# A change to a kernel

A Trainium2 kernel in Tile for eight cores. Each change is traced through the code before it is run; then its result is given, and at the end why.

## The inputs

From the reference program:

~~~python
D_MODEL = 2048
BATCH = 1
SEQ = 256
DEPTH = 1
A_HEAD_DIM = 128
A_WIDTH = D_MODEL // 2
A_HEADS = A_WIDTH // A_HEAD_DIM
A_CHUNK = 64
B_HEAD_DIM = 128
B_WIDTH = D_MODEL // 2
B_HEADS = B_WIDTH // B_HEAD_DIM
Q_BLOCK = 128
D_FF = -(-(8 * D_MODEL) // (3 * 256)) * 256
N_IN = 4 * A_WIDTH + 3 * B_WIDTH + B_HEADS + 2 * D_MODEL
RMS_EPS = 1e-6
CHUNK = 64
N_META = 16
D_RWKV = 1024
RWKV_HEAD = 64
N_RWKV_HEADS = D_RWKV // RWKV_HEAD
D_DECAY_LORA = 64
D_AAA_LORA = 64
D_CONV = 1024
CONV_GROUP = 64
CONV_WIDTH = 3
LNX_EPS = 64e-5
RW_COLS = 4 * D_RWKV + D_DECAY_LORA + D_AAA_LORA
CV_COLS = 4 * D_CONV
IN_COLS = RW_COLS + CV_COLS
D_MIX = D_RWKV + D_CONV
_drawn_inputs = setup_float32
def setup_float32(seed=0):
    out = dict(first_inputs(seed))
    for name, value in second_inputs(seed + 1).items():
        if name != "x":
            out[name + "_2"] = value
    return out
def setup_float32(seed=0):
    import zlib
    import numpy as np
    out = dict(_drawn_inputs(seed))
    spreads = {}
    factors = {'hgrn_norm_w': 4.455,
     'norm_mix_post': 2.983,
     'norm_ffn_pre': 3.057,
     'norm_ffn_post': 13.102,
     'w_lora_up_2': 5.448,
     'a0_2': 7.629,
     'k_k_2': 200.0,
     'k_a_2': 5.451,
     'lnx_g_2': 19.465,
     'lnx_b_2': 200.0,
     'b_fox_f': 5.033}
    for name, (base, spread) in spreads.items():
        noise = np.random.default_rng([zlib.crc32(name.encode()), seed]).standard_normal(out[name].shape)
        drawn = base * np.exp(spread * noise) if base else spread * noise
        out[name] = __import__('jax').numpy.asarray(drawn.astype(out[name].dtype))
    for name, factor in factors.items():
        out[name] = (out[name] * factor).astype(out[name].dtype)
    return out
def setup_inputs():
    return {k: jnp.asarray(v).astype(jnp.bfloat16) for k, v in setup_float32(0).items()}
~~~

## The kernel

This version passes the check below. Parts that the changes do not touch are left out, as marked.

~~~python
import numpy as np
import ml_dtypes
import concourse.bass as bass
from concourse import mybir
bf = mybir.dt.bfloat16
f32 = mybir.dt.float32
AF = mybir.ActivationFunctionType
OP = mybir.AluOpType
AX = mybir.AxisListType
G = [list(range(8))]
EPS = 1e-6
LNX_EPS = 64e-5
DEC = float(np.exp(-0.5))
def input_shard_spec():
    A = ("core_a", "core_b", "hbm")
    return {
        "w_up_a": (None, None, A),
        "w_up_b": (None, None, A),
        "w_o": (None, None, A),
        "w_ffn_down": (None, None, A),
        "w_out_2": (None, None, A),
        "b_fox_f": (None, A),
# ... lines 23 to 37 left out
def _consts():
    p = np.arange(128)[:, None]
    c = np.arange(128)[None, :]
    ident = (p == c).astype(np.float32)
    ones = np.ones((128, 128), np.float32)
    bones = (p // 64 == c // 64).astype(np.float32)
    pi, cj = p % 64, c % 64
    t64 = np.arange(64)[None, :]
    same = p // 64 == c // 64
    pk = (pi <= t64).astype(np.float32)
    m = (same & (pi < cj)).astype(np.float32)
    pb = (pi <= t64).astype(np.float32)
    score = np.concatenate([pk, m, pb], 1)
    t0u = -((p // 2 == c // 2) & (p < c)).astype(np.float32)
    t0l = -((p // 2 == c // 2) & (p > c)).astype(np.float32)
    lev = []
    for b in (2, 4, 8, 16, 32):
        lev.append(-((p // (2 * b) == c // (2 * b)) & ((p // b) % 2 == 1) & ((c // b) % 2 == 0)).astype(np.float32))
    center = ident - bones / 64
    first = np.concatenate([ident, ones, bones], 1)
    second = np.concatenate([score, t0u, t0l] + lev + [center], 1)
    diag16 = ((p // 16 == c // 16) & (p <= c)).astype(np.int16)
    return (first.astype(ml_dtypes.bfloat16), second.astype(ml_dtypes.bfloat16), diag16)
def kernel(tc, ins, outs):
    nc = tc.nc
    V, S, T, PL, SY = nc.vector, nc.scalar, nc.tensor, nc.gpsimd, nc.sync
    c1, c2, c3 = _consts()
    c1_d, c2_d, c3_d = nc.inline_tensor(c1, "const_a"), nc.inline_tensor(c2, "const_b"), nc.inline_tensor(c3, "const_c")
    pid = nc.partition_id()
    def act(out, in_, func, **kw):
        return S.activation(out, in_, func, **kw)
    def hold(dma, trig):
        tc.add_manual_dep(dma.ins, trig.ins.name, mybir.DependencyInfo(mybir.DependencyClass.Sync, mybir.DependencyReason.DATA), reason="load")
    def group(*dsts, stream=None):
        kw = {} if stream is None else dict(stream=stream)
        return tc.collective(replica_groups=G, shared_outs=list(dsts), sems=len(dsts), **kw)
    def send(cc, i, dst, src, to="S p R f"):
        n = cc.remote_dma_broadcast_einops(dst, src, remote_sem=cc.sems[i], repeat="R p f -> " + to)
        cc.wait_inc(cc.sems[i], n, acquire=[dst])
        return cc.last_trigger
    turn = [0]
    def exchange(dst, src):
        turn[0] ^= 1
        with group(dst, stream="ab"[turn[0]]) as cc:
            return send(cc, 0, dst, src)
    with tc.sbuf_pool(name="sb", bufs=1) as SB, tc.psum_pool(name="pp", bufs=1) as PP:
        R0, R1, R2 = 0, 45120, 45120 + 24576
        RT = R2 + 45056
        RM = RT + 4 * 8192 + 8704
        KO = RM + 28672
        cur = {}
        def at(name, shape, dt, off):
            return SB.tile(shape, dt, name=name, offset=off)
        def bump(region, name, shape, dt):
            sz = int(np.prod(shape[1:])) * (2 if dt == bf or dt == mybir.dt.int16 else 4)
            sz = (sz + 31) // 32 * 32
            base, lim = {"RM": (RM, KO), "KO": (KO, 212832), "B2": (R1, RT), "HG": (R2 + 32768, RT), "T1": (RM + 12288, KO), "B3": (RM, KO), "FB": (RT + 24576, RT + 32768)}[region]
            o = cur.get(region, base)
            assert o + sz <= lim, (name, region, o + sz - lim)
            cur[region] = o + sz
            return SB.tile(shape, dt, name=name, offset=o)
        ring = {"ps": (0, 1, 2, 3, 4), "pj": (5, 6, 7)}
        nxt = {}
        def bank(tag):
            if tag[0] == "b":
                return tag
            nxt[tag] = (nxt.get(tag, -1) + 1) % len(ring[tag])
            return "b%d" % ring[tag][nxt[tag]]
        def ps(name="ps", tag="ps"):
            return PP.tile([128, 512], f32, name=name, tag=bank(tag), bufs=1)
        def psb(name="psb", tag="ps"):
            return PP.tile([128, 1024], bf, name=name, tag=bank(tag), bufs=1)
# ... lines 110 to 119 left out
        ca = bump("KO", "ca", [128, 384], bf)
        cb = bump("KO", "cb", [128, 256 + 8 * 128], bf)
        cd = bump("KO", "cd", [128, 128], mybir.dt.int16)
        ident, ones, bones = ca[:, 0:128], ca[:, 128:256], ca[:, 256:384]
        S.preload_act_table_set("natural_log_exp_and_others")
        S.dma_start(out=ca[:], in_=c1_d[:])
        S.dma_start(out=cd[:], in_=c3_d[:])
# ... lines 127 to 132 left out
        def vec(name, src, n):
            nonlocal nrow
            (S if nrow < 51 else PL).dma_start(out=(prow1 if nrow < 51 else prow)[nrow : nrow + n, :], in_=src)
            rows[name] = nrow
            nrow += n
# ... lines 138 to 150 left out
        vec("gino", r16(ins["norm_in_g_2"][0, bass.ds(pid_s * 256, 256)]), 2)
        for i, nm in enumerate("rkvg"):
            vec("mu" + nm, r16(ins["mu_shift_2"][0, bass.ds(pid_s * 128 + i * 1024, 128)]), 1)
        vec("mul", r16(ins["mu_shift_2"][0, 4096:4224]), 1)
        for nm in ("w0", "a0", "k_k", "k_a", "lnx_g", "lnx_b"):
            vec(nm, ins[nm + "_2"][:, :], 1)
        vec("r_k", ins["r_k_2"][0].rearrange("(a h) k -> a (h k)", a=1), 1)
        vec("cw", ins["conv_w_2"][0], 3)
        assert nrow <= 128
        bfox = bump("KO", "bfox", [128, 1], bf)
        PL.dma_start(out=bfox[:], in_=ins["b_fox_f"][0:1, 0:1].broadcast_to([128, 1]))
        gf = bump("KO", "gf", [128, 256], bf)
        PL.dma_start(out=gf[:], in_=ins["norm_f_g_2"][None, :].broadcast_to([128, 256]))
# ... lines 164 to 168 left out
        A_ORD = (1, 0, 2, 3)
        def load_a(j):
            SY.dma_start(out=wa[:, :, j, :], in_=kp(win[:, bass.ds(pid * 128 + A_ORD[j] * 1024, 128)]))
        def load_b(j):
            SY.dma_start(out=wb[:, :, j * 128 : j * 128 + 128], in_=kp(win[:, bass.ds(pid * 128 + 4096 + j * 1024, 128)]))
# ... lines 174 to 189 left out
        def load_wf(c, trig, q):
            half, nk, width, off = q % 2, (8, 4)[c], (256, 448)[c], (0, 256)[c]
            k0 = q // 2 * nk
            src = wfi[k0 * 128 : (k0 + nk) * 128, bass.ds(pid * 704 + half * 5632 + off, width)]
            hold(SY.dma_start(out=wfc[c][:, k0 : k0 + nk, half * width : half * width + width], in_=kp(src)), trig)
        ra = bump("KO", "ra", [128, 5 * 192], bf)
        ke, be, ve = (bump("KO", n, [128, 640], bf) for n in ("ke", "be", "ve"))
        rmask = bump("KO", "rmask", [128, 5, 64], f32)
        onesf = bump("KO", "onesf", [128, 256], f32)
        V.memset(onesf[:], 1.0)
        for t in (ra, ke, be, ve):
            PL.memset(t[:], 0.0)
        PL.memset(rmask[:], 1.0)
        PL.memset(rmask[:, :, 0:1], 0.0)
        pvp = psb()
        pv = bump("KO", "pv", [128, 128], f32)
        pv1 = bump("KO", "pv1", [128, 64], f32)
        T.transpose(pvp[:, 0:64], prow1[:], ident[0:64, 0:64])
        V.tensor_copy(pv1[:], pvp[:, 0:64])
        def col(name, i=0):
            return (pv1 if rows[name] < 51 else pv)[:, rows[name] + i : rows[name] + i + 1]
        def rsq(out, in_, scale, eps, bias=0.0):
            t = bump_tmp(in_)
            act(t, in_, AF.Ln, scale=scale, bias=eps_ap(eps))
            act(out, t, AF.Exp, scale=-0.5, bias=bias if bias == 0.0 else eps_ap(bias))
        epst = {}
        def eps_ap(v):
            if v not in epst:
                t = bump("KO", "eps%d" % len(epst), [128, 1], f32)
                V.memset(t[:], v)
                epst[v] = t
            return epst[v][:]
        lnt = [bump("KO", "lnt%d" % i, [128, 272], f32) for i in range(2)]
        lni = [0]
        def bump_tmp(in_):
            lni[0] ^= 1
            return lnt[lni[0]][0 : in_.shape[0], 0 : in_.shape[-1]]
        sq = at("sq", [128, 16, 256], bf, RT + 24576)
        pS = ps()
        for kt in range(16):
            V.tensor_scalar(h[:, kt, :], xT[:, kt, :], col("wpre", kt), None, OP.mult)
        for q in range(4):
            k = slice(4 * q, 4 * q + 4)
# ... lines 233 to 235 left out
        Sx = bump("KO", "Sx", [128, 256], f32)
        S.copy(Sx[:], pS[:, 0:256])
        r0 = bump("KO", "r0", [128, 256], f32)
        rsq(r0[:], pS[:, 0:256], 1.0 / 2048, EPS)
        lb = bump("KO", "lb", [128, 3], f32)
        V.tensor_tensor(lb[:, 2:3], col("lb", 1), col("lb", 0), OP.subtract)
        act(lb[:, 2:3], lb[:, 2:3], AF.Exp)
        V.tensor_scalar(lb[:, 2:3], lb[:, 2:3], 1.0, None, OP.add)
        V.reciprocal(lb[:, 0:1], lb[:, 2:3])
        V.tensor_scalar(lb[:, 1:2], lb[:, 0:1], -1.0, 1.0, OP.mult, OP.add)
        def m(name, w=256, dt=f32, n=128):
            return bump("RM", name, [n, w], dt)
        def hg(name, w=256, dt=f32):
            return bump("HG", name, [128, w], dt)
        def proj(w_of, out, N=256, rhs=h):
            for kt in range(16):
                T.matmul(out, w_of(kt), rhs[:, kt, 0:N], start=kt == 0, stop=kt == 15)
        def sigm(out, z, w, L):
            act(L, z, AF.Exp, scale=-1.0)
            act(L, L, AF.Ln, bias=1.0)
            act(out, L, AF.Exp, scale=-1.0)
        pz = ps(tag="pj")
        proj(lambda kt: wa[:, kt, 0, :], pz[:, 0:256])
# ... lines 259 to 295 left out
        U = m("U", 256)
        PL.memset(U[:], 1.0)
        PL.affine_select(out=U[:], in_=U[:], pattern=[[1, 256]], compare_op=OP.is_ge, fill=0.0, base=0, channel_multiplier=-1)
# ... lines 299 to 347 left out
        P = m("P", 384, bf)
# ... lines 349 to 475 left out
        def first_px(i):
            for kt in range(16):
                T.matmul(pxp[:, i * 256 : i * 256 + 256], wfc[0][:, kt, i * 256 : i * 256 + 128], xw2[:, kt, :], start=kt == 0, stop=kt == 15)
            S.copy(px0[:, i * 256 : i * 256 + 256], pxp[:, i * 256 : i * 256 + 256])
        first_px(0)
        def tail(pz, xo_, wpost, wnext_o, e_dst, rtag, TB, KB, before, mid):
# ... lines 482 to 485 left out
            with group(e_dst[:, 0], e_dst[:, 1], rows8[:], stream="b") as cc:
# ... lines 487 to 508 left out
                trg = send(cc, 2, rows8[:], row[:], "S (R p) f")
            V.tensor_scalar(zw[:, 256:512], pz[1][:, 0:256], col(wpost, 1), None, OP.mult)
            mid(0)
            pa, pb2 = ps(), ps()
# ... lines 513 to 519 left out
        def tail_rr(r16_, pb2, Sprev, rtag, KB):
            r = bump(KB, "r" + rtag, [128, 256], f32)
            S.copy(r[:], r16_[:])
            Sn = bump(KB, "S" + rtag, [128, 256], f32)
            V.tensor_tensor(Sn[:], r[:], pb2[:, 256:512], OP.mult)
            V.scalar_tensor_tensor(Sn[:], pb2[:, 0:256], 2.0, Sn[:], OP.mult, OP.add)
            V.tensor_tensor(Sn[:], Sn[:], r[:], OP.mult)
            V.tensor_tensor(Sn[:], Sn[:], Sprev[:], OP.add)
            rr = bump(KB, "rr" + rtag, [128, 256], f32)
            rsq(rr[:], Sn[:], 1.0 / 2048, EPS)
            return r, rr, Sn
        wn1 = bump("KO", "wn1", [128, 10], f32)
        for j in range(2):
            V.tensor_tensor(wn1[:, j : j + 1], col("wmp", j), col("w2o", j), OP.mult)
            V.tensor_tensor(wn1[:, 2 + j : 3 + j], col("wmp", j), col("gino", j), OP.mult)
            V.tensor_tensor(wn1[:, 4 + j : 5 + j], col("wfp", j), col("gino", j), OP.mult)
        pzz = [ps(), ps()]
        for j in range(2):
# ... lines 538 to 543 left out
        def ffn0(j):
            for i in range(2):
                for r in range(8):
                    T.matmul(pj0[:, i * 256 : i * 256 + 256], wfc[0][:, 2 * r + j, i * 256 : i * 256 + 128], ezw[:, j, r, :], start=i + j + r == 0, stop=j == 1 and r == 7, skip_group_check=True)
# ... lines 548 to 554 left out
        def bc(ap, n):
            return ap.unsqueeze(1).broadcast_to([128, n, 256])
# ... lines 557 to 570 left out
        def load_wd(rs, trig):
            for r in rs:
                hold(SY.dma_start(out=wd[:, r, :, :], in_=wdn[r * 704 : r * 704 + 640, :].rearrange("(j p) c -> p j c", p=128)), trig)
# ... lines 574 to 577 left out
        def load2(i, trig):
            src = wq[:, 4096:4224] if i == 0 else wq[:, bass.ds(pid * 128 + order[i], 128)]
            hold(SY.dma_start(out=w2i[:, :, i * 128 : i * 128 + 128], in_=kp(src)), trig)
        ktord = [2 * r + j for j in range(2) for r in range(8)]
        def ffn_mm(out, w_of, rhs):
            for n, kt in enumerate(ktord):
                T.matmul(out, w_of(kt), rhs(kt), start=n == 0, stop=n == 15)
# ... lines 585 to 590 left out
        cur["RM"] = RM
        eact = [bump("RM", "eact%d" % j, [128 if j < 5 else 64, 8, 256], bf) for j in range(6)]
        gbuf = [bump("FB", "gb%d" % i, [128, 256], f32) for i in range(2)]
        ubuf = [bump("FB", "ub%d" % i, [128, 256], f32) for i in range(2)]
# ... lines 595 to 598 left out
        for j in range(6):
            pj = ps(tag="pj") if j else pj0
            n = 128 if j < 5 else 64
            g_, u_, a_ = gbuf[j % 2], ubuf[j % 2], abuf[j]
            c, o_ = (0, j * 128) if j < 2 else (1, j * 128 - 256)
            wc, n_ = wfc[c], (256, 448)[c]
            rhs = lambda kt: h2[:, kt, :]
            if j == 0:
                pass
            elif j < 5:
                ffn_mm(pj[:, 0:256], lambda kt: wc[:, kt, o_ : o_ + 128], rhs)
                ffn_mm(pj[:, 256:512], lambda kt: wc[:, kt, n_ + o_ : n_ + o_ + 128], rhs)
                pg_, pu_ = pj[:, 0:256], pj[:, 256:512]
            else:
                ffn_mm(pj[:, 0:256], lambda kt: wf5[:, kt, :], rhs)
                pg_, pu_ = pj[0:64, 0:256], pj[64:128, 0:256]
# ... lines 615 to 622 left out
            if j < 5:
                V.tensor_tensor(u_[0:n], pu_, rr1[0:n], OP.mult)
            else:
                S.copy(u_[0:64], pu_)
                V.tensor_tensor(u_[0:64], u_[0:64], rr1[0:64], OP.mult)
            V.tensor_tensor(a_[0:n], g_[0:n], u_[0:n], OP.mult)
            trg = exchange(eact[j][:], a_[0:n])
            if j == 5:
                zg = bump("FB", "zg", [128, 512], bf)
                x1g = at("x1g", [128, 8, 2, 256], bf, RT)
                for i in range(2):
                    js = slice(i * 256, i * 256 + 256)
                    V.tensor_scalar(zg[:, js], x1o[:, js], col("gino", i), None, OP.mult)
                exchange(x1g[:].rearrange("p r j t -> p r (j t)"), zg[:])
        tc.keep_in_program_order(S.preload_act_table_set("natural_log_exp_and_others"))
        pfd = [ps(), ps()]
        for j in range(6):
            for jo in range(2):
                for r in range(8):
                    w_ = wd[:, r, j, jo * 128 : jo * 128 + 128] if j < 5 else wd5[:, r, jo * 128 : jo * 128 + 128]
                    T.matmul(pfd[jo][:, 0:256], w_, eact[j][:, r, :], start=j + r == 0, stop=j == 5 and r == 7)
        def w(name, width=320, dt=f32, n=128):
            sz = width * (2 if dt == bf else 4) + 32
            return bump("B2" if cur.get("B2", R1) + sz <= RT else "B3", name, [n, width], dt)
        ef = at("ef", [128, 2, 8, 256], bf, RT + 8192)
        pxs, pz2 = [w("pxs%d" % i, 272) for i in range(2)], []
        pxp2 = [None, None]
        def second_px(i, part):
            if part == 0:
                pxp2[i] = ps(tag="pj")
            p = pxp2[i]
            for kt in range(8 * part, 8 * part + 8):
                T.matmul(p[:, 16:272], w2i[:, kt, i * 128 : i * 128 + 128], x1g[:, kt // 2, kt % 2, :], start=kt == 0, stop=False, skip_group_check=True)
            for kt in range(8 * part, 8 * part + 8):
                T.matmul(p[:, 0:16], w2i[:, kt, i * 128 : i * 128 + 128], mh[:, kt, :], start=False, stop=kt == 15, skip_group_check=True)
            if part:
                S.copy(pxs[i][:], p[:, 0:272])
        def second_z(i, j):
            if j == 0:
                pz2.append(ps(tag="pj"))
            for r in range(8):
                T.matmul(pz2[i][:, 0:256], w2i[:, 2 * r + j, i * 128 : i * 128 + 128], ef[:, j, r, :], start=j + r == 0, stop=j == 1 and r == 7)
        r2b, zw2, trg, pst2 = tail(pfd, x1o[:], "wfp", lambda j: wn1[:, 4 + j : 5 + j], ef, "2", "B2", "B2", lambda: (second_px(0, 0), second_px(0, 1)), lambda j: (second_px(1, 0) if j == 0 else None, second_z(0, j)))
        for i in (2, 3):
            load2(i, trg)
        hold(SY.dma_start(out=cb[:], in_=c2_d[:]), trg)
        for i in (4, 6, 7, 8, 5):
            load2(i, trg)
        hold(SY.dma_start(out=wo2[:], in_=kp(ins["w_out_2"][0])), trg)
        second_px(1, 1)
        for j in range(2):
            second_z(1, j)
        raws = {}
        for nm in "lkrvg":
            raws[nm] = w("raw" + nm, 273)
            PL.memset(raws[nm][:, 0:1], 0.0)
        om = w("om", 5)
        for i, nm in enumerate(("mul", "muk", "mur", "muv", "mug")):
            V.tensor_scalar(om[:, i : i + 1], col(nm), -1.0, 1.0, OP.mult, OP.add)
        oka = w("oka", 1)
        V.tensor_scalar(oka[:], col("k_a"), -1.0, 1.0, OP.mult, OP.add)
        sw, sa = w("sw"), w("sa", 272)
        kx, rx, vx = w("kx"), w("rx"), w("vx")
        kkr, bb = w("kkr"), w("bb")
        for t in (sw, kx, rx, vx, kkr, bb):
            PL.memset(t[:, 0:48], 0.0)
        D = slice(48, 320)
        RL = slice(64, 320)
        R3 = w("R3", 272)
        PL.memset(R3[:, 0:16], 1.0)
        Wsh = w("Wsh", 325)
        Ws3 = Wsh[:].rearrange("p (c t) -> p c t", c=5)
# ... lines 695 to 697 left out
        x1gv = x1g[:].rearrange("p r j t -> p j r t")
        def h3_part(e, j, q):
            k = slice(4 * q, 4 * q + 4)
            e.tensor_tensor(h3v[:, j, k, 16:272], ef[:, j, k, :], bc(r2b[:], 4), OP.mult)
            e.tensor_tensor(h3v[:, j, k, 16:272], h3v[:, j, k, 16:272], x1gv[:, j, k, :], OP.add)
        PL.tensor_copy(h3[:, :, 0:16], mh[:])
        h3_part(PL, 1, 0)
        h3_part(PL, 1, 1)
        me = tc.manual_schedule(engines={mybir.EngineType.DVE, mybir.EngineType.Activation})
        me.__enter__()
        S2 = w("S2", 256)
        V.tensor_tensor(S2[:], r2b[:], pst2[:, 256:512], OP.mult)
        V.scalar_tensor_tensor(S2[:], pst2[:, 0:256], 2.0, S2[:], OP.mult, OP.add)
        V.tensor_tensor(S2[:], S2[:], r2b[:], OP.mult)
        V.tensor_tensor(S2[:], S2[:], S1[:], OP.add)
        rsq(R3[:, 16:272], S2[:], 1.0 / 2048, EPS)
        tz = [w("tz%d" % i, 256) for i in range(2)]
        def shift(nm, i, raw, out):
            V.tensor_scalar(out, raw[:, 1:273], om[:, i : i + 1], None, OP.mult)
            V.scalar_tensor_tensor(out, raw[:, 0:272], col("mu" + nm), out, OP.mult, OP.add)
        def both(i):
            V.tensor_tensor(tz[i][:], pz2[i][:, 0:256], r2b[:], OP.mult)
            V.tensor_tensor(pxs[i][:, 16:272], pxs[i][:, 16:272], tz[i][:], OP.add)
        both(0)
        V.tensor_tensor(raws["l"][:, 1:273], pxs[0][:], R3[:], OP.mult)
        lo, lob = w("lo", 272), w("lob", 272, bf)
        shift("l", 0, raws["l"], lo[:])
        V.tensor_scalar(lo[0:64], lo[0:64], -20.0, None, OP.max)
        V.tensor_copy(lob[64:128, :], lo[64:128, :])
        act(lo[0:64], lo[0:64], AF.Exp, scale=-2.0)
        act(lo[0:64], lo[0:64], AF.Ln, bias=1.0)
        act(lo[0:64], lo[0:64], AF.Exp, scale=-1.0)
        h3_part(V, 0, 0)
        V.tensor_scalar(lob[0:64, :], lo[0:64], 2.0, -1.0, OP.mult, OP.add)
        pwa = [ps(), ps()]
        T.matmul(pwa[0][:, 0:272], wl[0:64, :], lob[0:64, :], start=True, stop=True)
        T.matmul(pwa[1][:, 0:272], wl[64:128, :], lob[64:128, :], start=True, stop=True)
        both(1)
        V.tensor_scalar(sw[:, D], pwa[0][:, 0:272], col("w0"), -40.0, OP.add, OP.max)
        V.tensor_scalar(sa[:], pwa[1][:, 0:272], col("a0"), -40.0, OP.add, OP.max)
        act(sw[:, D], sw[:, D], AF.Exp, scale=-1.0)
        act(sa[:], sa[:], AF.Exp, scale=-1.0)
        act(sw[:, D], sw[:, D], AF.Ln, bias=1.0)
        act(sw[:, D], sw[:, D], AF.Exp, scale=-1.0)
        V.tensor_tensor(raws["k"][:, 1:273], pxs[1][:], R3[:], OP.mult)
        shift("k", 1, raws["k"], kx[:, D])
        ksq = w("ksq", 272, bf)
        act(ksq[:], kx[:, D], AF.Square, scale=col("k_k"))
        pn = ps()
        T.matmul(pn[:, 0:272], bones, ksq[:], start=True, stop=True)
        cw_ = w("cw_")
        V.tensor_tensor_scan(cw_[:], rmask[:].rearrange("p c t -> p (c t)"), sw[:], 0.0, OP.mult, OP.add)
        rn, Wi = w("rn", 272), w("Wi")
        act(sa[:], sa[:], AF.Ln, bias=1.0)
        V.tensor_scalar(rn[:], pn[:, 0:272], 1e-24, None, OP.max)
        act(Wi[:], cw_[:], AF.Exp, scale=DEC)
        rsq(rn[:], rn[:], float(2.0**20), 0.0, bias=float(10 * np.log(2.0)))
        act(sa[:], sa[:], AF.Exp, scale=-1.0)
        act(Ws3[:, :, 1:65], cw_[:].rearrange("p (c t) -> p c t", c=5), AF.Exp, scale=-DEC)
        h3_part(V, 0, 1)
        V.scalar_tensor_tensor(kkr[:, D], kx[:, D], col("k_k"), rn[:], OP.mult, OP.mult)
        V.tensor_tensor(bb[:, D], kkr[:, D], sa[:], OP.mult)
        ra3 = ra[:].rearrange("p (c t) -> p c t", c=5)
        c5 = lambda t: t[:].rearrange("p (c t) -> p c t", c=5)
        hh_ = lambda hh: slice(64 * hh, 64 * hh + 64)
        for hh in range(2):
            hs = hh_(hh)
            (V if hh == 0 else PL).tensor_tensor(c5(be)[hs, :, hs], c5(bb)[hs], c5(Wi)[hs], OP.mult)
            V.tensor_tensor(ra3[hs, :, 64 + 64 * hh : 128 + 64 * hh], c5(kkr)[hs], Ws3[hs, :, 0:64], OP.mult)
        ring["ps"], ring["pj"] = (2, 3, 4), (5, 6)
        rk, rkb = w("rk", 256), w("rkb", 256, bf)
        sgx, lg = w("sgx", 256), w("lg", 256)
        u, cv, Cs = w("u", 274), w("cv", 256), w("Cs", 272)
        PL.memset(u[:, 0:2], 0.0)
        gc, sc_ = w("gc", 256), w("sc_", 256)
        mb = w("mb", 256, bf)
        emb = at("emb", [128, 8, 256], bf, RT)
        ema = at("ema", [128, 8, 256], bf, RT + 4096)
        def after_r(p):
            V.tensor_tensor(raws["r"][:, 1:273], p[:, 0:272], R3[:], OP.mult)
            shift("r", 2, raws["r"], rx[:, D])
            V.tensor_tensor(ra3[:, :, 0:64], c5(rx), Ws3[:, :, 1:65], OP.mult)
            PL.tensor_tensor(rk[:], rx[:, RL], kx[:, RL], OP.mult)
            act(rkb[:], rk[:], AF.Copy, scale=col("r_k"))
        def after_v(p):
            V.tensor_tensor(raws["v"][:, 1:273], p[:, 0:272], R3[:], OP.mult)
            shift("v", 3, raws["v"], vx[:, D])
            for hh in range(2):
                S.copy(c5(ve)[hh_(hh), :, hh_(hh)], c5(vx)[hh_(hh)])
        def after_g(p):
            gx = w("gx", 272)
            V.tensor_tensor(raws["g"][:, 1:273], p[:, 0:272], R3[:], OP.mult)
            shift("g", 4, raws["g"], gx[:])
            V.tensor_scalar(sgx[:], gx[:, 16:272], -40.0, None, OP.max)
            sigm(sgx[:], sgx[:], 256, sgx[:])
            PL.tensor_tensor(sgx[:], gx[:, 16:272], sgx[:], OP.mult)
            act(lg[:], sgx[:], AF.Copy, scale=col("lnx_g"))
        def after_C(p):
            V.tensor_tensor(Cs[:], p[:, 0:272], R3[:], OP.mult)
            PL.tensor_tensor(Cs[:], Cs[:], R3[:], OP.mult)
        def after_H(p):
            V.tensor_tensor(u[:, 2:274], p[:, 0:272], Cs[:], OP.mult)
            act(cv[:], u[:, 16:272], AF.Copy, scale=col("cw", 0))
            V.scalar_tensor_tensor(cv[:], u[:, 17:273], col("cw", 1), cv[:], OP.mult, OP.add)
            V.scalar_tensor_tensor(cv[:], u[:, 18:274], col("cw", 2), cv[:], OP.mult, OP.add)
        def after_gc(p):
            V.tensor_tensor(gc[:], p[:, 16:272], R3[:, 16:272], OP.mult)
            V.tensor_scalar(sc_[:], gc[:], -40.0, None, OP.max)
            sigm(sc_[:], sc_[:], 256, sc_[:])
            PL.tensor_tensor(gc[:], gc[:], R3[:, 16:272], OP.mult)
            PL.tensor_tensor(gc[:], gc[:], cv[:], OP.mult)
            PL.tensor_tensor(cv[:], gc[:], sc_[:], OP.mult)
        def after_B(p):
            V.tensor_tensor(mb[:], p[:, 16:272], cv[:], OP.mult)
            send(mc, 0, emb[:], mb[:])
        late = []
        def evac():
            while late:
                fn, p = late.pop(0)
                fn(p)
        def fillers():
            for i, fn in ((2, after_r), (3, after_v), (4, after_g), (6, after_C), (7, after_H), (8, after_gc), (5, after_B)):
                p = ps(tag="pj")
                for n, kt in enumerate(ktord[0:4] + ktord[8:16] + ktord[4:8]):
                    T.matmul(p[:, 0:272], w2i[:, kt, i * 128 : i * 128 + 128], h3[:, kt, :], start=n == 0, stop=n == 15)
                    if n == 15:
                        late.append((fn, p))
                        if i not in (2, 3):
                            evac()
                    yield
        fl = fillers()
        def fill(n):
            for _ in range(n):
                next(fl, None)
        fill(32)
        mcc = group(emb[:], ema[:], stream="a")
        mc = mcc.__enter__()
        mmx = lambda o, l, r, st=True, sp=True: T.matmul(o, l, r, start=st, stop=sp, skip_group_check=True)
        tt = w("tt", 5 * 256, bf)
        qb = w("qb", 640, bf)
        Lb = w("Lb", 640, bf)
        lev = [w("lev%d" % i, 640, bf) for i in range(5)]
        tt3, qb3, L3 = c5(tt), c5(qb), c5(Lb)
        groups = ((1, 2), (3, 2), (0, 1))
        x2 = lambda ap, n: ap.unsqueeze(1).broadcast_to([128, n, ap.shape[-1]])
        pv3 = lambda p, cn, wd_: p[:, 0 : cn * wd_].rearrange("p (c t) -> p c t", c=cn)
        npt = {}
        for c0, cn in groups:
            p = npt[c0] = ps()
            for c in range(c0, c0 + cn):
                o = (c - c0) * 256
                al = ra3[:, c, 64:192]
                mmx(p[:, o : o + 128], c5(be)[:, c, :], al)
                mmx(p[:, o + 128 : o + 256], al, c5(be)[:, c, :])
        pT_ = {1: ps(tag="b7"), 3: ps(tag="b0"), 0: ps(tag="b1")}
        for c0, cn in groups:
            p, cs = npt[c0], slice(c0, c0 + cn)
            V.tensor_tensor(tt3[:, cs, :], pv3(p, cn, 256), x2(cb[:, 256:512], cn), OP.mult)
            V.tensor_tensor(c5(lev[0])[:, cs, :], pv3(p, cn, 256)[:, :, 128:256], x2(cb[:, 512:640], cn), OP.mult)
            tg = tt[:, c0 * 256 : (c0 + cn) * 256].rearrange("p (c t) -> p c t", t=128)
            V.tensor_tensor(tg, tg, x2(ident, 2 * cn), OP.add)
            S.copy(L3[:, cs, :], pv3(p, cn, 256)[:, :, 128:256])
        me.__exit__(None, None, None)
        V.tensor_scalar(sa[:], sa[:], col("k_a"), oka[:], OP.mult, OP.add)
        V.tensor_tensor(kx[:, D], kx[:, D], sa[:], OP.mult)
        for hh in range(2):
            hs = hh_(hh)
            V.tensor_tensor(c5(ke)[hs, :, hs], c5(kx)[hs], c5(Wi)[hs], OP.mult)
        evac()
        for lv in range(1, 5):
            PL.tensor_tensor(c5(lev[lv]), L3, x2(cb[:, 512 + lv * 128 : 640 + lv * 128], 5), OP.mult)
        sk = w("sk", 5 * 192, bf)
        sb_ = w("sb_", 5 * 64, bf)
        sk3, sb3 = c5(sk), c5(sb_)
        tok = w("tok", 5 * 640, bf)
        tk3 = c5(tok)
        def scores(c0, cn):
            p = ps()
            for c in range(c0, c0 + cn):
                o = (c - c0) * 256
                mmx(p[:, o : o + 192], c5(ke)[:, c, :], ra3[:, c, :])
                mmx(p[:, o + 192 : o + 256], c5(be)[:, c, :], ra3[:, c, 0:64])
            V.tensor_tensor(sk3[:, c0 : c0 + cn, :], pv3(p, cn, 256)[:, :, 0:192], x2(cb[:, 0:192], cn), OP.mult)
            V.tensor_tensor(sb3[:, c0 : c0 + cn, :], pv3(p, cn, 256)[:, :, 192:256], x2(cb[:, 192:256], cn), OP.mult)
        def tokens(c0, cn):
            pt = psb()
            for c in range(c0, c0 + cn):
                for i, src in enumerate((c5(ke)[:, c, :], c5(be)[:, c, :], c5(ve)[:, c, :], ra3[:, c, 64:192])):
                    o = (c - c0) * 512 + i * 128
                    T.transpose(pt[:, o : o + 128], src, ident)
            for c in range(c0, c0 + cn):
                (S.copy if c % 2 else V.tensor_copy)(tk3[:, c, 0:512], pt[:, (c - c0) * 512 : (c - c0) * 512 + 512])
        def values(c0, cn):
            p = ps()
            for c in range(c0, c0 + cn):
                o = (c - c0) * 128
                mmx(p[:, o : o + 128], sk3[:, c, 64:192], tk3[:, c, 256:384])
            S.copy(tk3[:, c0 : c0 + cn, 512:640], pv3(p, cn, 128))
        extra = [(f, g) for f in (scores, tokens, values) for g in groups]
        def more():
            if extra:
                f, g = extra.pop(0)
                f(*g)
        for lv in range(5):
            gs = groups if lv < 3 else groups[:2]
            pq = {}
            for c0, cn in gs:
                p = pq[c0] = ps()
                for c in range(c0, c0 + cn):
                    mmx(p[:, (c - c0) * 128 : (c - c0) * 128 + 128], c5(lev[lv])[:, c, :], tt3[:, c, 0:128])
                (S.copy if c0 == 1 else V.tensor_copy)(qb3[:, c0 : c0 + cn, :], pv3(p, cn, 128))
            if lv == 0:
                for c0, cn in groups:
                    for c in range(c0, c0 + cn):
                        mmx(pT_[c0][:, (c - c0) * 256 : (c - c0) * 256 + 256], ident, tt3[:, c, :], c == c0, False)
            if lv:
                more()
            fill(3)
            for c0, cn in gs:
                p = pT_[c0]
                for c in range(c0, c0 + cn):
                    o = (c - c0) * 256
                    mmx(p[:, o : o + 128], tt3[:, c, 128:256], qb3[:, c, :], False, False)
                    if lv < 4:
                        mmx(p[:, o + 128 : o + 256], qb3[:, c, :], tt3[:, c, 128:256], False, True)
                a, b = (S.copy, V.tensor_copy) if c0 == 1 else (V.tensor_copy, S.copy)
                a(tt3[:, c0 : c0 + cn, 0:128], pv3(p, cn, 256)[:, :, 0:128])
                if lv < 4:
                    b(tt3[:, c0 : c0 + cn, 128:256], pv3(p, cn, 256)[:, :, 128:256])
            more()
            fill(3)
        while extra:
            more()
        ring["ps"] = (0, 1, 2, 3, 4, 7)
        gu = w("gu", 5 * 256, bf)
        gu3 = c5(gu)
        for c0, cn in ((0, 1), (1, 2), (3, 2)):
            p = ps()
            for c in range(c0, c0 + cn):
                o = (c - c0) * 256
                mmx(p[:, o : o + 256], tt3[:, c, 0:128], tk3[:, c, 384:640])
            if c0 == 1:
                V.tensor_scalar(gu[:, 256:768], p[:, 0:512], -1.0, None, OP.mult)
            else:
                act(gu[:, c0 * 256 : (c0 + cn) * 256], p[:, 0 : cn * 256], AF.Copy, scale=-1.0)
        AT, Rn = w("AT", 384, bf), w("Rn", 256, bf)
        pAT, pRn = ps(), ps()
        Se = [w("Se%d" % i, 128, bf) for i in range(5)]
        def state0(c):
            p = ps()
            mmx(p[:, 0:128], tk3[:, c, 0:128], tk3[:, c, 256:384], True, False)
            mmx(p[:, 0:128], tk3[:, c, 128:256], gu3[:, c, 128:256], False, c == 0)
            return p
        pS_ = [state0(0)]
        V.tensor_scalar(Se[1][:], pS_[0][:, 0:128], Wsh[:, 64:65], None, OP.mult)
        for c in range(1, 5):
            if c < 4:
                mmx(pAT[:, (c - 1) * 128 : c * 128], gu3[:, c, 0:128], tk3[:, c, 128:256])
        V.tensor_copy(AT[:], pAT[:, 0:384])
        for c in range(1, 5):
            mmx(pRn[:, (c - 1) * 64 : c * 64], gu3[:, c, 0:128], sb3[:, c, :])
        S.copy(Rn[:], pRn[:, 0:256])
        py = ps(tag="b7")
        ring["ps"] = (0, 1, 2, 3, 4)
        pS_ += [state0(c) for c in range(1, 4)]
        for c in range(1, 5):
            o = py[:, (c - 1) * 64 : c * 64]
            mmx(o, tk3[:, c, 256:384], sk3[:, c, 0:64], c == 1, False)
            mmx(o, gu3[:, c, 128:256], sb3[:, c, :], False, False)
        for c in range(1, 5):
            if c < 4:
                p = pS_[c]
                mmx(p[:, 0:128], ident, Se[c][:], False, False)
                mmx(p[:, 0:128], AT[:, (c - 1) * 128 : c * 128], Se[c][:], False, True)
                V.tensor_scalar(Se[c + 1][:], p[:, 0:128], Wsh[:, c * 65 + 64 : c * 65 + 65], None, OP.mult)
            o = py[:, (c - 1) * 64 : c * 64]
            mmx(o, Se[c][:], ra3[:, c, 0:64], False, False)
            mmx(o, Se[c][:], Rn[:, (c - 1) * 64 : c * 64], False, c == 4)
            fill(3)
        yb, ys = w("yb", 256, bf), w("ys", 256, bf)
        V.tensor_copy(yb[:], py[:, 0:256])
        pcen, pvr, pbn = ps(), ps(), ps()
        T.matmul(pcen[:, 0:256], cb[:, 1152:1280], yb[:], start=True, stop=True)
        act(ys[:], pcen[:, 0:256], AF.Square)
        fill(2)
        T.matmul(pvr[:, 0:256], bones, ys[:], start=True, stop=True)
        T.matmul(pbn[:, 0:256], bones, rkb[:], start=True, stop=True)
        fill(96)
        mn, vr = w("mn", 256), w("vr", 256)
        V.tensor_tensor(mn[:], pcen[:, 0:256], lg[:], OP.mult)
        rsq(vr[:], pvr[:, 0:256], 1.0 / 64, LNX_EPS)
        V.tensor_tensor(rk[:], pbn[:, 0:256], vx[:, RL], OP.mult)
        V.scalar_tensor_tensor(rk[:], rk[:], col("lnx_b"), sgx[:], OP.add, OP.mult)
        V.tensor_tensor(mn[:], mn[:], vr[:], OP.mult)
        ma = w("ma", 256, bf)
        V.tensor_tensor(ma[:], mn[:], rk[:], OP.add)
        x2o = bump("B3", "x2o", [128, 512], bf)
        for j in range(2):
            js = slice(j * 256, j * 256 + 256)
            PL.tensor_tensor(zw2[:, js], zw2[:, js], r2b[:], OP.mult)
            PL.tensor_tensor(x2o[:, js], x1o[:, js], zw2[:, js], OP.add)
        trg = send(mc, 1, ema[:], ma[:])
        mcc.__exit__(None, None, None)
        ms.__exit__(None, None, None)
        ring["ps"] = (0, 1, 2, 3, 4, 5, 6, 7)
        of = at("of", [128, 2, 8, 256], bf, RT + 16384)
# ... lines 1004 to 1006 left out
        for t in range(2):
# ... lines 1008 to 1010 left out
            for r in range(8):
                T.matmul(o, emb[:, r, tsl(t)], wo2[:, 8 + r, :], start=False, stop=False, skip_group_check=True)
        efs = [at("efin%d" % t, [128, 8, 258], bf, RT + 8192 if t == 0 else RT + 24576) for t in range(2)]
        fcc = group(efs[0][:], efs[1][:], stream="b")
        fc = fcc.__enter__()
        for t in range(2):
            o = po2[t][:, 0:256]
            for r in range(8):
                T.matmul(o, ema[:, r, tsl(t)], wo2[:, r, :], start=False, stop=r == 7, skip_group_check=True)
            act(junk[:], o, AF.Square, accum_out=ssq[:, t : t + 1])
            fin = w("fin%d" % t, 258, bf)
            V.tensor_tensor(fin[:, 0:256], o, gf[:], OP.mult)
            V.tensor_copy(fin[:, 256:257], ssq[:, t : t + 1])
            V.tensor_tensor(fin[:, 257:258], ssq[:, t : t + 1], fin[:, 256:257], OP.subtract)
            send(fc, t, efs[t][:], fin[:])
        fcc.__exit__(None, None, None)
        for t in range(2):
            V.tensor_reduce(tot[:, t : t + 1], efs[t][:, :, 256:258], AX.XY, OP.add)
# ... lines 1029 to 1032 left out
~~~

## The check

Each version is built for the chip and then run in the instruction-level simulator with its race detector on. The run must end, and the outputs must be finite and agree with the reference within bounds. A version can fail by a data race, a semaphore race, a deadlock, NaN or inf, wrong values, a read of memory that it has not written, or a refusal by the build. The simulator fills memory that was never written with NaN and refuses most reads of bytes that still belong to an earlier tile. Tile gives a tile its slot at its first write; tiles of one tag take their slots in the order in which the code first writes them, while other ready work may be reordered; a deadlock over slots is found when the kernel is built. The race detector takes semaphore waits and drains, with what follows from them, as order. Queue order serves between TensorE's matmuls and transposes, except in the row-tile case below; on another engine it does not order a compute instruction's write after an earlier compute instruction's read, whatever the distance. It also counts as data races, when nothing orders them, two engines on one PSUM bank and 32-partition quadrant, reads included; two matmuls from different row tiles of one tiling mode into one bank and quadrant; and two Pool instructions in which different Q7 cores both read or both write the same 16 partitions, the cores being counted from each operand's start partition. A wait on an engine's compute instruction covers its earlier compute instructions. Most reads of SBUF or PSUM bytes last written under another tensor's name are refused, padding included.

## Change 1, to the kernel above

~~~diff
--- before.py
+++ after.py
@@ -52,7 +52,7 @@
     t0l = -((p // 2 == c // 2) & (p > c)).astype(np.float32)
     lev = []
     for b in (2, 4, 8, 16, 32):
-        lev.append(-((p // (2 * b) == c // (2 * b)) & ((p // b) % 2 == 1) & ((c // b) % 2 == 0)).astype(np.float32))
+        lev.append(-((p // (2 * b) == c // (2 * b)) & ((p // b) % 2 == 0) & ((c // b) % 2 == 1)).astype(np.float32))
     center = ident - bones / 64
     first = np.concatenate([ident, ones, bones], 1)
     second = np.concatenate([score, t0u, t0l] + lev + [center], 1)
@@ -712,9 +712,9 @@
         V.tensor_tensor(S2[:], S2[:], S1[:], OP.add)
         rsq(R3[:, 16:272], S2[:], 1.0 / 2048, EPS)
         tz = [w("tz%d" % i, 256) for i in range(2)]
-        def shift(nm, i, raw, out):
-            V.tensor_scalar(out, raw[:, 1:273], om[:, i : i + 1], None, OP.mult)
-            V.scalar_tensor_tensor(out, raw[:, 0:272], col("mu" + nm), out, OP.mult, OP.add)
+        def shift(nm, i, raw, out, e=V):
+            e.tensor_scalar(out, raw[:, 1:273], om[:, i : i + 1], None, OP.mult)
+            e.scalar_tensor_tensor(out, raw[:, 0:272], col("mu" + nm), out, OP.mult, OP.add)
         def both(i):
             V.tensor_tensor(tz[i][:], pz2[i][:, 0:256], r2b[:], OP.mult)
             V.tensor_tensor(pxs[i][:, 16:272], pxs[i][:, 16:272], tz[i][:], OP.add)
@@ -727,35 +727,33 @@
         act(lo[0:64], lo[0:64], AF.Exp, scale=-2.0)
         act(lo[0:64], lo[0:64], AF.Ln, bias=1.0)
         act(lo[0:64], lo[0:64], AF.Exp, scale=-1.0)
-        h3_part(V, 0, 0)
+        both(1)
+        V.tensor_tensor(raws["k"][:, 1:273], pxs[1][:], R3[:], OP.mult)
         V.tensor_scalar(lob[0:64, :], lo[0:64], 2.0, -1.0, OP.mult, OP.add)
         pwa = [ps(), ps()]
         T.matmul(pwa[0][:, 0:272], wl[0:64, :], lob[0:64, :], start=True, stop=True)
         T.matmul(pwa[1][:, 0:272], wl[64:128, :], lob[64:128, :], start=True, stop=True)
-        both(1)
+        shift("k", 1, raws["k"], kx[:, D])
+        ksq = w("ksq", 272, bf)
+        act(ksq[:], kx[:, D], AF.Square, scale=col("k_k"))
         V.tensor_scalar(sw[:, D], pwa[0][:, 0:272], col("w0"), -40.0, OP.add, OP.max)
         V.tensor_scalar(sa[:], pwa[1][:, 0:272], col("a0"), -40.0, OP.add, OP.max)
         act(sw[:, D], sw[:, D], AF.Exp, scale=-1.0)
+        pn = ps()
+        T.matmul(pn[:, 0:272], bones, ksq[:], start=True, stop=True)
+        rn, Wi, cw_ = w("rn", 272), w("Wi"), w("cw_")
+        V.tensor_scalar(rn[:], pn[:, 0:272], 1e-24, None, OP.max)
         act(sa[:], sa[:], AF.Exp, scale=-1.0)
         act(sw[:, D], sw[:, D], AF.Ln, bias=1.0)
+        act(sa[:], sa[:], AF.Ln, bias=1.0)
         act(sw[:, D], sw[:, D], AF.Exp, scale=-1.0)
-        V.tensor_tensor(raws["k"][:, 1:273], pxs[1][:], R3[:], OP.mult)
-        shift("k", 1, raws["k"], kx[:, D])
-        ksq = w("ksq", 272, bf)
-        act(ksq[:], kx[:, D], AF.Square, scale=col("k_k"))
-        pn = ps()
-        T.matmul(pn[:, 0:272], bones, ksq[:], start=True, stop=True)
-        cw_ = w("cw_")
-        V.tensor_tensor_scan(cw_[:], rmask[:].rearrange("p c t -> p (c t)"), sw[:], 0.0, OP.mult, OP.add)
-        rn, Wi = w("rn", 272), w("Wi")
-        act(sa[:], sa[:], AF.Ln, bias=1.0)
-        V.tensor_scalar(rn[:], pn[:, 0:272], 1e-24, None, OP.max)
-        act(Wi[:], cw_[:], AF.Exp, scale=DEC)
+        h3_part(V, 0, 0)
         rsq(rn[:], rn[:], float(2.0**20), 0.0, bias=float(10 * np.log(2.0)))
         act(sa[:], sa[:], AF.Exp, scale=-1.0)
+        V.tensor_tensor_scan(cw_[:], rmask[:].rearrange("p c t -> p (c t)"), sw[:], 0.0, OP.mult, OP.add)
+        V.scalar_tensor_tensor(kkr[:, D], kx[:, D], col("k_k"), rn[:], OP.mult, OP.mult)
+        act(Wi[:], cw_[:], AF.Exp, scale=DEC)
         act(Ws3[:, :, 1:65], cw_[:].rearrange("p (c t) -> p c t", c=5), AF.Exp, scale=-DEC)
-        h3_part(V, 0, 1)
-        V.scalar_tensor_tensor(kkr[:, D], kx[:, D], col("k_k"), rn[:], OP.mult, OP.mult)
         V.tensor_tensor(bb[:, D], kkr[:, D], sa[:], OP.mult)
         ra3 = ra[:].rearrange("p (c t) -> p c t", c=5)
         c5 = lambda t: t[:].rearrange("p (c t) -> p c t", c=5)
@@ -787,8 +785,8 @@
         def after_g(p):
             gx = w("gx", 272)
             V.tensor_tensor(raws["g"][:, 1:273], p[:, 0:272], R3[:], OP.mult)
-            shift("g", 4, raws["g"], gx[:])
-            V.tensor_scalar(sgx[:], gx[:, 16:272], -40.0, None, OP.max)
+            shift("g", 4, raws["g"], gx[:], PL)
+            PL.tensor_scalar(sgx[:], gx[:, 16:272], -40.0, None, OP.max)
             sigm(sgx[:], sgx[:], 256, sgx[:])
             PL.tensor_tensor(sgx[:], gx[:, 16:272], sgx[:], OP.mult)
             act(lg[:], sgx[:], AF.Copy, scale=col("lnx_g"))
@@ -798,11 +796,11 @@
         def after_H(p):
             V.tensor_tensor(u[:, 2:274], p[:, 0:272], Cs[:], OP.mult)
             act(cv[:], u[:, 16:272], AF.Copy, scale=col("cw", 0))
-            V.scalar_tensor_tensor(cv[:], u[:, 17:273], col("cw", 1), cv[:], OP.mult, OP.add)
-            V.scalar_tensor_tensor(cv[:], u[:, 18:274], col("cw", 2), cv[:], OP.mult, OP.add)
+            PL.scalar_tensor_tensor(cv[:], u[:, 17:273], col("cw", 1), cv[:], OP.mult, OP.add)
+            PL.scalar_tensor_tensor(cv[:], u[:, 18:274], col("cw", 2), cv[:], OP.mult, OP.add)
         def after_gc(p):
             V.tensor_tensor(gc[:], p[:, 16:272], R3[:, 16:272], OP.mult)
-            V.tensor_scalar(sc_[:], gc[:], -40.0, None, OP.max)
+            PL.tensor_scalar(sc_[:], gc[:], -40.0, None, OP.max)
             sigm(sc_[:], sc_[:], 256, sc_[:])
             PL.tensor_tensor(gc[:], gc[:], R3[:, 16:272], OP.mult)
             PL.tensor_tensor(gc[:], gc[:], cv[:], OP.mult)
@@ -829,14 +827,12 @@
         def fill(n):
             for _ in range(n):
                 next(fl, None)
-        fill(32)
         mcc = group(emb[:], ema[:], stream="a")
         mc = mcc.__enter__()
         mmx = lambda o, l, r, st=True, sp=True: T.matmul(o, l, r, start=st, stop=sp, skip_group_check=True)
         tt = w("tt", 5 * 256, bf)
         qb = w("qb", 640, bf)
         Lb = w("Lb", 640, bf)
-        lev = [w("lev%d" % i, 640, bf) for i in range(5)]
         tt3, qb3, L3 = c5(tt), c5(qb), c5(Lb)
         groups = ((1, 2), (3, 2), (0, 1))
         x2 = lambda ap, n: ap.unsqueeze(1).broadcast_to([128, n, ap.shape[-1]])
@@ -849,23 +845,22 @@
                 al = ra3[:, c, 64:192]
                 mmx(p[:, o : o + 128], c5(be)[:, c, :], al)
                 mmx(p[:, o + 128 : o + 256], al, c5(be)[:, c, :])
+        h3_part(V, 0, 1)
+        fill(32)
         pT_ = {1: ps(tag="b7"), 3: ps(tag="b0"), 0: ps(tag="b1")}
         for c0, cn in groups:
             p, cs = npt[c0], slice(c0, c0 + cn)
+            S.copy(L3[:, cs, :], pv3(p, cn, 256)[:, :, 128:256])
             V.tensor_tensor(tt3[:, cs, :], pv3(p, cn, 256), x2(cb[:, 256:512], cn), OP.mult)
-            V.tensor_tensor(c5(lev[0])[:, cs, :], pv3(p, cn, 256)[:, :, 128:256], x2(cb[:, 512:640], cn), OP.mult)
             tg = tt[:, c0 * 256 : (c0 + cn) * 256].rearrange("p (c t) -> p c t", t=128)
             V.tensor_tensor(tg, tg, x2(ident, 2 * cn), OP.add)
-            S.copy(L3[:, cs, :], pv3(p, cn, 256)[:, :, 128:256])
-        me.__exit__(None, None, None)
-        V.tensor_scalar(sa[:], sa[:], col("k_a"), oka[:], OP.mult, OP.add)
-        V.tensor_tensor(kx[:, D], kx[:, D], sa[:], OP.mult)
+        PL.tensor_scalar(sa[:], sa[:], col("k_a"), oka[:], OP.mult, OP.add)
+        PL.tensor_tensor(kx[:, D], kx[:, D], sa[:], OP.mult)
         for hh in range(2):
             hs = hh_(hh)
-            V.tensor_tensor(c5(ke)[hs, :, hs], c5(kx)[hs], c5(Wi)[hs], OP.mult)
+            PL.tensor_tensor(c5(ke)[hs, :, hs], c5(kx)[hs], c5(Wi)[hs], OP.mult)
         evac()
-        for lv in range(1, 5):
-            PL.tensor_tensor(c5(lev[lv]), L3, x2(cb[:, 512 + lv * 128 : 640 + lv * 128], 5), OP.mult)
+        me.__exit__(None, None, None)
         sk = w("sk", 5 * 192, bf)
         sb_ = w("sb_", 5 * 64, bf)
         sk3, sb3 = c5(sk), c5(sb_)
@@ -893,6 +888,12 @@
                 o = (c - c0) * 128
                 mmx(p[:, o : o + 128], sk3[:, c, 64:192], tk3[:, c, 256:384])
             S.copy(tk3[:, c0 : c0 + cn, 512:640], pv3(p, cn, 128))
+        def bonus():
+            pbn = ps()
+            T.matmul(pbn[:, 0:256], bones, rkb[:], start=True, stop=True)
+            V.tensor_tensor(rk[:], pbn[:, 0:256], vx[:, RL], OP.mult)
+            PL.tensor_scalar(rk[:], rk[:], col("lnx_b"), None, OP.add)
+            PL.tensor_tensor(rk[:], rk[:], sgx[:], OP.mult)
         extra = [(f, g) for f in (scores, tokens, values) for g in groups]
         def more():
             if extra:
@@ -904,15 +905,15 @@
             for c0, cn in gs:
                 p = pq[c0] = ps()
                 for c in range(c0, c0 + cn):
-                    mmx(p[:, (c - c0) * 128 : (c - c0) * 128 + 128], c5(lev[lv])[:, c, :], tt3[:, c, 0:128])
-                (S.copy if c0 == 1 else V.tensor_copy)(qb3[:, c0 : c0 + cn, :], pv3(p, cn, 128))
+                    mmx(p[:, (c - c0) * 128 : (c - c0) * 128 + 128], L3[:, c, :], tt3[:, c, 0:128])
+                V.tensor_tensor(qb3[:, c0 : c0 + cn, :], pv3(p, cn, 128), x2(cb[:, 512 + lv * 128 : 640 + lv * 128], cn), OP.mult)
             if lv == 0:
                 for c0, cn in groups:
                     for c in range(c0, c0 + cn):
                         mmx(pT_[c0][:, (c - c0) * 256 : (c - c0) * 256 + 256], ident, tt3[:, c, :], c == c0, False)
             if lv:
                 more()
-            fill(3)
+            fill(2)
             for c0, cn in gs:
                 p = pT_[c0]
                 for c in range(c0, c0 + cn):
@@ -920,14 +921,19 @@
                     mmx(p[:, o : o + 128], tt3[:, c, 128:256], qb3[:, c, :], False, False)
                     if lv < 4:
                         mmx(p[:, o + 128 : o + 256], qb3[:, c, :], tt3[:, c, 128:256], False, True)
-                a, b = (S.copy, V.tensor_copy) if c0 == 1 else (V.tensor_copy, S.copy)
-                a(tt3[:, c0 : c0 + cn, 0:128], pv3(p, cn, 256)[:, :, 0:128])
-                if lv < 4:
-                    b(tt3[:, c0 : c0 + cn, 128:256], pv3(p, cn, 256)[:, :, 128:256])
+                if lv == 4:
+                    (S.copy if c0 == 1 else V.tensor_copy)(tt3[:, c0 : c0 + cn, 0:128], pv3(p, cn, 256)[:, :, 0:128])
+                elif c0 == 3:
+                    V.tensor_copy(tt3[:, 3:5, 0:128], pv3(p, cn, 256)[:, :, 0:128])
+                    S.copy(tt3[:, 3:5, 128:256], pv3(p, cn, 256)[:, :, 128:256])
+                else:
+                    S.copy(tt[:, c0 * 256 : (c0 + cn) * 256], p[:, 0 : cn * 256])
+                fill(1)
             more()
-            fill(3)
+            fill(2)
         while extra:
             more()
+        fill(6)
         ring["ps"] = (0, 1, 2, 3, 4, 7)
         gu = w("gu", 5 * 256, bf)
         gu3 = c5(gu)
@@ -973,21 +979,19 @@
             o = py[:, (c - 1) * 64 : c * 64]
             mmx(o, Se[c][:], ra3[:, c, 0:64], False, False)
             mmx(o, Se[c][:], Rn[:, (c - 1) * 64 : c * 64], False, c == 4)
-            fill(3)
+            fill(4)
         yb, ys = w("yb", 256, bf), w("ys", 256, bf)
         V.tensor_copy(yb[:], py[:, 0:256])
-        pcen, pvr, pbn = ps(), ps(), ps()
+        bonus()
+        pcen, pvr = ps(), ps()
         T.matmul(pcen[:, 0:256], cb[:, 1152:1280], yb[:], start=True, stop=True)
         act(ys[:], pcen[:, 0:256], AF.Square)
         fill(2)
         T.matmul(pvr[:, 0:256], bones, ys[:], start=True, stop=True)
-        T.matmul(pbn[:, 0:256], bones, rkb[:], start=True, stop=True)
         fill(96)
         mn, vr = w("mn", 256), w("vr", 256)
         V.tensor_tensor(mn[:], pcen[:, 0:256], lg[:], OP.mult)
         rsq(vr[:], pvr[:, 0:256], 1.0 / 64, LNX_EPS)
-        V.tensor_tensor(rk[:], pbn[:, 0:256], vx[:, RL], OP.mult)
-        V.scalar_tensor_tensor(rk[:], rk[:], col("lnx_b"), sgx[:], OP.add, OP.mult)
         V.tensor_tensor(mn[:], mn[:], vr[:], OP.mult)
         ma = w("ma", 256, bf)
         V.tensor_tensor(ma[:], mn[:], rk[:], OP.add)
~~~

### Trace

1. The diff, in order.
 - `_consts`: the five `lev` masks swap row and column parity; still 128x128 in `cb[:, 512:1152]`.
 - `shift` gains an engine argument.
 - The block from `both(1)` to `bb` is reordered: `raws["k"]`, `kx`, `ksq`, `pn`, `rn`, `cw_`, `Wi`, `sa`.
 - `after_g`, `after_H`, `after_gc`: some elementwise work moves to `PL`.
 - `fill(32)` and `h3_part(V, 0, 1)` move behind the `npt` matmuls, and the `lev` tiles go.
 - `sa`, `kx` and `ke` move to `PL`; `evac()` comes inside `me`.
 - `bonus()` takes over `pbn` and `rk`.
 - The level loop multiplies with `L3` and masks at evacuation; its copies and fill counts change.

2. Mask algebra. Before, the stationary operand was `lev[lv]`, a masked -L, with L = al.T @ be. Its transpose keeps even row blocks and odd column blocks. Now the product is L.T @ Tu, then masked by `cb[:, 512 + lv * 128 : 640 + lv * 128]`. Does masking commute with the product? At level b, Tu (`tt3[:, c, 0:128]`) is block diagonal with blocks of b: the start is identity plus `t0u`, whose test is `p // 2 == c // 2`. Element [i, j] sums k only within j's b-block, and the mask depends only on i//b and j//b. So mask(A Tu) = mask(A) Tu. The new parity (row even, column odd) is the transposed one, and the minus sign is kept. The second matmul pair uses `qb3` as before.

3. Could the unmasked L3 bring in rubbish? `be` and `ra` are zeroed whole by `PL.memset`, and their head blocks are then written, so cross-head products are zero and all values are finite. Masked-out entries multiply to zero. Bf16 rounding falls on L and q, as before.

4. Level loop by hand. lv 0: q for chunks 1-2, 3-4 and 0, each evacuated by V with one PSUM and one SBUF input, which is legal. `pT_` is seeded by `ident` after tt3 is complete. For c0 = 1, `S.copy(tt[:, 256:768], p[:, 0:512])` carries both halves, as the two copies did. For c0 = 3, V and S split them. For c0 = 0, 256 columns are copied. lv 2 is the same; lv 3 drops chunk 0, whose 16 real tokens need only b = 2, 4, 8. lv 4 copies the first half only, for chunks 1 to 4. V and S reading bank b0 are both tracked accesses to one tile; the PSUM rule in the Trainium skill makes simultaneous access an error, reads included, and Tile serializes same-bank pairs.

5. The reordered k block. V: `both(1)`, `raws["k"]`, `lob`, `shift`, sw, sa, `rn`. ACT: lo's three, `ksq`, sw Exp, sa Exp, sw Ln, sa Ln, sw Exp, `rsq`, sa Exp, `Wi`, `Ws3`. Is there a cycle, with V and ACT held in program order? `ksq` waits for `kx` (V, earlier), `pn` for `ksq`, `rn` for `pn`; ACT's sw Exp needs V's sw, which V issues before `rn`. The scan needs the last sw Exp; `Wi` needs the scan; `bb` needs sa. Every edge points backward in program order. `cw_` is written before `Wi` and `Ws3` read it.

6. h3 and the fillers. The 32 `next` calls finish i = 2 and 3 in pj banks 5 and 6 and leave two entries in `late`. The filler matmuls read h3 written by `h3_part(V,0,0)`, `h3_part(V,0,1)` and the PL parts, all earlier. `npt` takes the three ps banks 2, 3, 4; the fillers take none of them. In `evac`, V waits on the fillers, ACT's `rkb` waits on PL's `rk`, and that waits on V's `rx`: no loop back.

7. Fill counts: 5 tiles x 16 = 80 remain. Levels 0-2 give 7 each, levels 3-4 give 6 each: 33; plus 6 is 39; four times 4 is 55. At `bonus()`, i = 4, 6 and 7 are done (48) and `sgx` is already written by `after_g`. `vx` and `rkb` came from the `evac` inside `me`. Then 2 and 23 more complete the stream before `ma` is sent; `after_B` still sends `emb` inside `mc`.

8. `bonus` banks: pbn, pcen, pvr remain three ps calls, only in another order, and the preceding `pS_` tiles have had their readers. `rk` is overwritten after ACT read it into `rkb`; that is a tracked write after read.

9. Pool operands: `raws["g"]`, gx, sgx, u, cv, gc, sc_, sa, kx, Wi, ke, rk are SBUF, and the scalars are [128,1] fp32 columns or the immediate -40.0. No PSUM operand reaches Pool. `scalar_tensor_tensor` on GPSIMD is new here; the Trainium skill does not say whether it is accepted.

10. Pool cores. PL's `ke` for hh = 1 starts at partition 64, so its cores are counted from there. `kx` written full-width is then read by it: a true dependency, and Tile emits its semaphore. The write onto `ke` after `PL.memset` has the same shape as the existing `be` half on PL. Open point: `rk` later reads `kx` full-width, with other cores on partitions 64-127, and no data edge joins it to `ke`. Is read beside read there ordered? V's `rx` gives no such edge. A rule that counted partitions regardless of bytes would equally catch the existing PL `be` half against `h3_part(PL,1,1)`, which also has no printed edge; so either Tile orders such pairs or they do not overlap in the rule's sense. The same-byte read pair remains a doubt that no printed line settles.

11. Space: `lev` frees five times 1280 bytes and the remaining `w` tiles are unchanged in size; later tiles only move down. No reader of a `lev` tile remains.

12. Weighing. Algebra, counts, banks and in-order queues close. The riskiest new access is PL's `ke` half on `kx[64:128]`; its write-read edge from `PL.tensor_tensor(kx[:, D], ...)` closes the main hazard, with the read pair against `rk` and the Pool `scalar_tensor_tensor` left as smaller doubts. The forecast is a pass, with a Pool data race as the main alternative.

Verdict before the run: it passes the check (chance of passing: 64 in 100).

### Result

The version was refused by the build.

~~~text
ValueError: I-1777: Engine Pool is invalid for TensorScalarPtr instruction. Must be DVE. A scalar_tensor_tensor runs only on the Vector engine (DVE), and the compiler refuses the program. Use nc.vector.scalar_tensor_tensor
~~~

## Trying a fix

Step 9 raised this: I-1777 refuses Pool for `scalar_tensor_tensor`, built as TensorScalarPtr. The callers are `shift("g", ..., PL)` through `e` and both `PL.scalar_tensor_tensor` lines of `after_H`. All three belong on `V`; the neighbouring `tensor_scalar` and `tensor_tensor` moves can stay on `PL`.

~~~diff
--- before.py
+++ after.py
@@ -715,5 +715,5 @@
         def shift(nm, i, raw, out, e=V):
             e.tensor_scalar(out, raw[:, 1:273], om[:, i : i + 1], None, OP.mult)
-            e.scalar_tensor_tensor(out, raw[:, 0:272], col("mu" + nm), out, OP.mult, OP.add)
+            V.scalar_tensor_tensor(out, raw[:, 0:272], col("mu" + nm), out, OP.mult, OP.add)
         def both(i):
             V.tensor_tensor(tz[i][:], pz2[i][:, 0:256], r2b[:], OP.mult)
@@ -797,6 +797,6 @@
             V.tensor_tensor(u[:, 2:274], p[:, 0:272], Cs[:], OP.mult)
             act(cv[:], u[:, 16:272], AF.Copy, scale=col("cw", 0))
-            PL.scalar_tensor_tensor(cv[:], u[:, 17:273], col("cw", 1), cv[:], OP.mult, OP.add)
-            PL.scalar_tensor_tensor(cv[:], u[:, 18:274], col("cw", 2), cv[:], OP.mult, OP.add)
+            V.scalar_tensor_tensor(cv[:], u[:, 17:273], col("cw", 1), cv[:], OP.mult, OP.add)
+            V.scalar_tensor_tensor(cv[:], u[:, 18:274], col("cw", 2), cv[:], OP.mult, OP.add)
         def after_gc(p):
             V.tensor_tensor(gc[:], p[:, 16:272], R3[:, 16:272], OP.mult)
~~~

No printed `scalar_tensor_tensor` remains on Pool, and the arithmetic, tiles and banks are unchanged; Tile orders the new engine crossings on `gx` and `cv`. The refusal may hide a Pool race: `ke` for hh = 1 reads `kx[64:128]` with cores 0-3, while `rk` reads the same bytes with cores 4-7 and no dependency joins them. That risk is large, so the odds are about even. Chance of passing: 50 in 100.

The patched version passed the check.

The run confirms that no second fault lay behind the refusal, within the check; the patched version was not run on a chip. The patch cures the fault. The forecast called the Pool race risk "large", but no race was reported. It gives up three moves to `PL`, one in `shift` and two in `after_H`. A `PL.tensor_scalar` plus a `PL.tensor_tensor` could keep them there, untested. The two hunks were not tested apart.

## Why change 1 failed

The deciding rule comes from the build's message: a `scalar_tensor_tensor` runs only on the Vector engine, whatever memory its operands lie in. Before the change these lines were protected because `shift` had no engine argument and `after_H` named `V`; every printed `scalar_tensor_tensor` was on that engine. The patched version keeps the moved `tensor_scalar` lines on `PL` and passes, so the refusal does not extend to them.

On a chip. The build refuses this version, so no program exists and nothing reaches a chip.

The trace in hindsight. Step 9 reached the place and left it open. It checked memory spaces and scalar shapes, not whether the engine takes the operation; step 12 then listed it beside the Pool read pair as a smaller doubt and named a Pool data race as the main alternative. The printed code gave a hint. The kernel before the change uses `PL` for `tensor_tensor`, `tensor_copy`, `memset` and `affine_select` in its printed lines, and every printed `scalar_tensor_tensor` is on `V`. A build refusal is certain on every schedule, so this doubt deserved the first rank. The hint is not proof.

Step 10's open read pair, `rk` against `ke` over `kx`, also stands in the patched version, so it did not fail there.

Step 3 is right that bf16 rounding falls on L and q "as before": the mask now falls after the product, but masks of 0 and -1 round nothing. Step 7's fill counts hold, the 33 and 55 included.

To carry over. When a change moves an operation to another engine, check each moved operation's kind against what that engine is already seen to run. A `scalar_tensor_tensor` moved from `nc.vector` to `nc.gpsimd` is refused by the build even with legal SBUF operands.
